# A change to a kernel

A Trainium2 kernel in Tile for eight cores. Each change is traced through the code before it is run; then its result is given, and at the end why.

## The inputs

From the reference program:

~~~python
D_MODEL = 1024
BATCH = 1
SEQ = 512
DEPTH = 1
HEAD_DIM = 64
FOX_HEADS = 4
FOX_W = FOX_HEADS * HEAD_DIM
CONV_W = 256
CONV_K = 3
MLSTM_HEADS = 4
MLSTM_W = MLSTM_HEADS * HEAD_DIM
MLSTM_CHUNK = 64
SWA_Q_HEADS = 8
SWA_KV_HEADS = 2
SWA_W = SWA_Q_HEADS * HEAD_DIM
SWA_KV_W = SWA_KV_HEADS * HEAD_DIM
WINDOW = 128
Q_BLOCK = 128
REL_BUCKETS = 32
REL_MAX_DIST = 128
N_BRANCH = 4
D_FF = -(-8 * D_MODEL // (3 * 256)) * 256
EPS = 1e-6
SPLIT_SIZES = (FOX_W, FOX_W, FOX_W, FOX_HEADS,
               CONV_W, CONV_W, CONV_W,
               MLSTM_W, MLSTM_W, MLSTM_W, MLSTM_HEADS, MLSTM_HEADS, MLSTM_W,
               SWA_W, SWA_KV_W, SWA_KV_W,
               N_BRANCH * D_MODEL)
IN_COLS = sum(SPLIT_SIZES)
kernel_name = 'hybrid_fox_conv_mlstm_swa_block'
_drawn_inputs = setup_float32
def setup_float32(seed: int = 0) -> dict:
    key = jax.random.key(0)
    ks = jax.random.split(key, 24)
    def nrm(k, shape, scale):
        return jax.random.normal(k, shape, jnp.float32) * scale
    return {
        'x': nrm(ks[0], (BATCH, SEQ, D_MODEL), 1.0),
        'rel_bias': nrm(ks[1], (REL_BUCKETS, SWA_Q_HEADS), 0.5),
        'attn_norm': 1.0 + nrm(ks[2], (DEPTH, D_MODEL), 0.05),
        'w_in': nrm(ks[3], (DEPTH, D_MODEL, IN_COLS), D_MODEL ** -0.5),
        'fox_f_bias': 3.0 + nrm(ks[4], (DEPTH, FOX_HEADS), 1.0),
        'fox_q_gain': 1.0 + nrm(ks[5], (DEPTH, HEAD_DIM), 0.05),
        'fox_k_gain': 1.0 + nrm(ks[6], (DEPTH, HEAD_DIM), 0.05),
        'conv_w': nrm(ks[7], (DEPTH, CONV_K, CONV_W), CONV_K ** -0.5),
        'mlstm_i_bias': nrm(ks[8], (DEPTH, MLSTM_HEADS), 0.1),
        'mlstm_f_bias': 4.0 + nrm(ks[9], (DEPTH, MLSTM_HEADS), 1.0),
        'mlstm_h_gain': 1.0 + nrm(ks[10], (DEPTH, MLSTM_W), 0.05),
        'swa_q_gain': 1.0 + nrm(ks[11], (DEPTH, HEAD_DIM), 0.05),
        'swa_k_gain': 1.0 + nrm(ks[12], (DEPTH, HEAD_DIM), 0.05),
        'swa_sinks': nrm(ks[13], (DEPTH, SWA_Q_HEADS), 1.0),
        'w_fox_out': nrm(ks[14], (DEPTH, FOX_W, D_MODEL), FOX_W ** -0.5),
        'w_conv_out': nrm(ks[15], (DEPTH, CONV_W, D_MODEL), CONV_W ** -0.5),
        'w_mlstm_out': nrm(ks[16], (DEPTH, MLSTM_W, D_MODEL), MLSTM_W ** -0.5),
        'w_swa_out': nrm(ks[17], (DEPTH, SWA_W, D_MODEL), SWA_W ** -0.5),
        'w_merge_out': nrm(ks[18], (DEPTH, D_MODEL, D_MODEL), D_MODEL ** -0.5),
        'ffn_norm': 1.0 + nrm(ks[19], (DEPTH, D_MODEL), 0.05),
        'w_gate': nrm(ks[20], (DEPTH, D_MODEL, D_FF), D_MODEL ** -0.5),
        'w_up': nrm(ks[21], (DEPTH, D_MODEL, D_FF), D_MODEL ** -0.5),
        'w_down': nrm(ks[22], (DEPTH, D_FF, D_MODEL), D_FF ** -0.5),
    }
def setup_float32(seed=0):
    import zlib
    import numpy as np
    out = dict(_drawn_inputs(seed))
    spreads = {}
    factors = {'fox_q_gain': 7.141,
     'fox_k_gain': 7.031,
     'mlstm_i_bias': 64.0,
     'mlstm_h_gain': 4.112,
     'swa_q_gain': 8.0,
     'swa_k_gain': 8.0,
     'swa_sinks': 200.0,
     'rel_bias': 3.178}
    for name, (base, spread) in spreads.items():
        noise = np.random.default_rng([zlib.crc32(name.encode()), seed]).standard_normal(out[name].shape)
        drawn = base * np.exp(spread * noise) if base else spread * noise
        out[name] = __import__('jax').numpy.asarray(drawn.astype(out[name].dtype))
    for name, factor in factors.items():
        out[name] = (out[name] * factor).astype(out[name].dtype)
    return out
def setup_inputs():
    return {k: jnp.asarray(v).astype(jnp.bfloat16) for k, v in setup_float32(0).items()}
~~~

## The kernel

This version passes the check below. Parts that the changes do not touch are left out, as marked.

~~~python
import math
import numpy as np
import ml_dtypes
from concourse import mybir, bass
BF = mybir.dt.bfloat16
F32 = mybir.dt.float32
ALU = mybir.AluOpType
ACT = mybir.ActivationFunctionType
AX = mybir.AxisListType
ALL8 = ("core_a", "core_b", "hbm")
NEG = -30000.0
EPS = 1e-6
CHUNKS = [[0, 1], [2, 3]]
def input_shard_spec():
    col = (None, None, ALL8)
    return {
        "w_fox_out": col, "w_conv_out": col, "w_mlstm_out": col, "w_swa_out": col,
        "w_merge_out": col, "w_gate": col, "w_up": col, "w_down": col,
        "conv_w": col, "ffn_norm": (None, ALL8),
        "mlstm_h_gain": (None, ALL8), "swa_sinks": (None, ALL8), "rel_bias": (None, ALL8),
    }
def _bucket(dist):
    n = np.maximum(dist, 0)
    nf = np.maximum(n, 1).astype(np.float32)
# ... lines 25 to 50 stand in the diff
        wp = es.enter_context(tc.sbuf_pool(name="w", bufs=1))
        sp = es.enter_context(tc.sbuf_pool(name="s", bufs=1))
# ... lines 53 to 86 stand in the diff
        def wcols(dst, off, eng=None):
            (eng or nc.sync).dma_start(out=dst, in_=w_in[:, :, bass.ds(off, dst.shape[-1])], allow_slow_non_contiguous=True)
        h = nc.s_assert_within(pid >> 1, 0, 3)
        kv = nc.s_assert_within(pid >> 2, 0, 1)
# ... lines 91 to 93 left out
        lb = wp.tile([128, 3], BF, name="lb")
        for j, nm in enumerate(("fox_f_bias", "mlstm_i_bias", "mlstm_f_bias")):
            nc.sync.dma_start(out=lb[:, j:j + 1], in_=ins[nm][0:1, bass.ds(h, 1)].to_broadcast([128, 1]))
        wcols(W1[:, :, 0:64], h * 64)
# ... lines 98 to 119 stand in the diff
        other = nc.s_assert_within(h * 128 - pid * 32 + 32, 0, 224)
        wcols(W2[:, :, 128:160], other + 2052)
        wcols(W2[:, :, 160:224], h * 64 + 1540)
        wcols(W2[:, :, 224:288], h * 64 + 1796)
# ... lines 124 to 129 stand in the diff
        nc.sync.dma_start(out=xo[:], in_=xs[:, :, bass.ds(pid * 128, 128)])
        WO = wp.tile([128, 10, 128], BF, name="WO")
        gi = 0
        for nm, ng in (("w_fox_out", 2), ("w_conv_out", 2), ("w_mlstm_out", 2), ("w_swa_out", 4)):
            wr = ins[nm][0].rearrange("(r g p) n -> g r p n", r=8, p=16)
# ... lines 135 to 140 stand in the diff
        nc.sync.dma_start(out=WF[:, :, 0, :], in_=ins["w_gate"][0].rearrange("(t p) n -> p t n", p=128))
        nc.sync.dma_start(out=WF[:, :, 1, :], in_=ins["w_up"][0].rearrange("(t p) n -> p t n", p=128))
# ... lines 143 to 152 stand in the diff
        nhalf = wp.tile([128, 16], F32, name="nhalf")
# ... lines 154 to 184 stand in the diff
        xn = st([128, 4, 1024], BF, "xn")
        lg = st([128, 4, 3], F32, "lg")
        qkf = st([128, 4, 2, 66], BF, "qkf")
        qks = st([128, 4, 2, 64], BF, "qks")
        nc.vector.memset(qkf[:, :, 0, 64:66], 1.0)
        VF = st([128, 4, 33], BF, "VF")
        VSM = st([128, 4, 2, 65], BF, "VSM")
        nc.gpsimd.memset(VF[:, :, 32:33], 1.0)
# ... lines 193 to 196 left out
        cb = st([128, 4, 32], F32, "cb")
        czw = st([128, 4, 3, 32], BF, "czw")
        lf = st([128, 4, 2], F32, "lf")
# ... lines 200 to 205 stand in the diff
        kTs = st([64, 512], BF, "kTs")
        mqT = st([64, 512], BF, "mqT")
        mkT = st([64, 512], BF, "mkT")
        junk = st([128, 1024], BF, "junk")
        def xnorm(t):
            r = rstd[:, t:t + 1]
            nc.scalar.activation(out=junk[:], in_=x[:, t, :], func=ACT.Square, accum_out=ssx[:, t:t + 1])
            nc.vector.tensor_scalar(out=r, in0=ssx[:, t:t + 1], scalar1=1.0 / 1024, scalar2=EPS, op0=ALU.mult, op1=ALU.add)
            powm(r, r)
            nc.vector.scalar_tensor_tensor(out=xn[:, t, :], in0=x[:, t, :], scalar=r, in1=gat[:], op0=ALU.mult, op1=ALU.mult)
        def transp(t):
            px = ps([128, 8, 128], BF)
            for k in range(8):
                nc.tensor.transpose(px[:, k, :], xn[:, t, k * 128:(k + 1) * 128], I)
            nc.scalar.copy(out=xT[:, :, t * 128:(t + 1) * 128], in_=px[:])
# ... lines 221 to 226 left out
        def tsl(ch):
            return slice(ch[0], ch[-1] + 1)
        def csl(ch):
            return slice(ch[0] * 128, (ch[-1] + 1) * 128)
        def proj1(ch):
            p = proj(ch, W1, 259)
            T = tsl(ch)
            nc.vector.tensor_tensor(out=lg[:, T, :], in0=p[:, :, 256:259], in1=lb[:].unsqueeze(1).to_broadcast([128, 2, 3]), op=ALU.add)
            for j, t in enumerate(ch):
                pv = p[:, j, 0:256].rearrange("p (a b) -> p a b", a=4)
# ... lines 237 to 243 left out
                nc.vector.tensor_tensor(out=qkf[:, t, :, 0:64], in0=pv[:, 0:2, :], in1=rq[:, 0:2].unsqueeze(2).to_broadcast([128, 2, 64]), op=ALU.mult)
                nc.vector.tensor_tensor(out=qks[:, t, :, :], in0=pv[:, 2:4, :], in1=rq[:, 2:4].unsqueeze(2).to_broadcast([128, 2, 64]), op=ALU.mult)
        def logsig():
            src = lg[:, :, 0:3:2]
            e = st([128, 4, 2], F32, "lse")
            nc.vector.scalar_tensor_tensor(out=e[:], in0=src, scalar=-1.0, in1=src, op0=ALU.mult, op1=ALU.min)
            nc.scalar.activation(out=e[:], in_=e[:], func=ACT.Exp)
            nc.scalar.activation(out=e[:], in_=e[:], func=ACT.Ln, bias=epsb[:, 1:2])
            nc.vector.scalar_tensor_tensor(out=lf[:], in0=src, scalar=0.0, in1=e[:], op0=ALU.min, op1=ALU.subtract)
            nc.vector.tensor_copy(out=lfh[:, :, 0, :], in_=lf[:])
            nc.vector.tensor_tensor(out=lfh[:, :, 1, :], in0=lf[:], in1=lfh[:, :, 0, :], op=ALU.subtract)
        def cums():
            pc = ps([128, 4, 2])
            for t in range(4):
                for u in range(t + 1):
                    for v in range(2):
                        nc.tensor.matmul(pc[:, t, :], lhsT=TRI if u == t else ONE, rhs=lfh[:, u, v, :], start=u == 0 and v == 0, stop=u == t and v == 1)
# ... lines 261 to 267 stand in the diff
            for i, t in enumerate(ch):
                for j in range(2):
                    nc.tensor.transpose(p[0:64, 2 + j, i, :], qks[:, t, j, :], I)
            for i, t in enumerate(ch):
                for j in range(2):
                    nc.tensor.transpose(p[:, j, i, :], qkf[:, t, j, :], I)
            nc.vector.tensor_scalar(out=qTs[:, C], in0=p[0:64, 2, :, :], scalar1=qg[0:64, 1:2], scalar2=None, op0=ALU.mult)
            nc.scalar.copy(out=kTs[:, C], in_=p[0:64, 3, :, :])
            nc.vector.tensor_scalar(out=qTf[:, C], in0=p[:, 0, :, :], scalar1=qg[:, 0:1], scalar2=None, op0=ALU.mult)
            nc.scalar.copy(out=kTf[:, C], in_=p[:, 1, :, :])
        def proj2(ch):
            p = proj(ch, W2, 416)
            T, C = tsl(ch), csl(ch)
            nc.scalar.copy(out=mqk[:, T, :], in_=p[:, :, 160:288])
            nc.scalar.copy(out=VF[:, T, 0:32], in_=p[:, :, 0:32])
            nc.vector.tensor_copy(out=VSM[:, T, :, 0:64], in_=p[:, :, 32:160].rearrange("p t (a b) -> p t a b", a=2))
            cc = rp.tile([128, 2, 32], F32, name="cc")
            nc.scalar.copy(out=cc[:], in_=p[:, :, 384:416])
            nc.vector.tensor_tensor(out=cz[:, T, :], in0=p[:, :, 320:352], in1=cc[:], op=ALU.mult)
            nc.scalar.copy(out=cb[:, T, :], in_=p[:, :, 352:384])
            nc.scalar.activation(out=tmo[:, T, :], in_=p[:, :, 288:320], func=ACT.Tanh, scale=0.5)
            nc.gpsimd.tensor_scalar(out=tmo[:, T, :], in0=tmo[:, T, :], scalar1=0.5, scalar2=0.5, op0=ALU.mult, op1=ALU.add)
            for t in ch:
                nc.gpsimd.tensor_tensor(out=czw[:, t, :, :], in0=cw[:], in1=cz[:, t, :].unsqueeze(1).to_broadcast([128, 3, 32]), op=ALU.mult)
            pt = ps([64, 2, 2, 128], BF)
            for i, t in enumerate(ch):
                for j in range(2):
                    nc.tensor.transpose(pt[:, j, i, :], mqk[:, t, j * 64:(j + 1) * 64], I)
            nc.vector.tensor_scalar(out=mqT[:, C], in0=pt[:, 0, :, :], scalar1=0.125, scalar2=None, op0=ALU.mult)
# ... lines 297 to 311 stand in the diff
            g = st([128, 4], F32, "mng")
            nc.vector.tensor_tensor(out=g[:], in0=pn[:], in1=B_n[:], op=ALU.add)
            nc.scalar.activation(out=Mn[:], in_=g[:], func=ACT.Exp)
# ... lines 315 to 334 stand in the diff
        hx = []
        hxa = []
        aT = []
        aTa = []
        ob = []
        oba = []
        for ci, ch in enumerate(CHUNKS):
            n = len(ch)
            hx.append(st([128, n * 130], BF, f"hx{ci}"))
            hxa.append(st([128, 8, n * 130], BF, f"hxa{ci}"))
        for t in range(4):
            aT.append(st([128, 3, 128], BF, f"aT{t}"))
# ... lines 347 to 355 stand in the diff
                nc.tensor.matmul(p1[:], lhsT=qTf[:, c], rhs=kTf[:, 0:n], start=True, stop=False)
# ... lines 357 to 378 stand in the diff
                if t == 0:
                    nc.tensor.matmul(p1[:, 0, 0, :], lhsT=I, rhs=NG, start=False, stop=False)
                    nc.tensor.matmul(p1[:, 0, 1, :], lhsT=qTs[:, 0:128], rhs=kTs[:, 0:128], start=False, stop=False)
                else:
                    nc.tensor.matmul(p1[:, j, :, :], lhsT=qTs[:, t * 128:(t + 1) * 128], rhs=kTs[:, (t - 1) * 128:(t + 1) * 128], start=False, stop=j == 1)
            m = rp.tile([128, 2], F32, name="sm")
            nc.vector.tensor_reduce(out=m[:], in_=p1[:], axis=AX.XY, op=ALU.max)
            mb = rp.tile([128, 2], BF, name="smb")
            nc.vector.tensor_scalar(out=mb[:], in0=m[:], scalar1=sinkf[:], scalar2=None, op0=ALU.max)
            dg = rp.tile([128, 2, 128], BF, name="sdg")
# ... lines 389 to 394 stand in the diff
                for b in range(2):
                    u = t - 1 + b
                    if u < 0:
                        nc.tensor.matmul(p2[:, j, b, :], lhsT=I, rhs=NG, start=False, stop=False)
                    else:
                        nc.tensor.matmul(p2[:, j, b, :], lhsT=kTs[:, u * 128:(u + 1) * 128], rhs=qTs[:, t * 128:(t + 1) * 128], start=False, stop=False)
            for j in range(2):
# ... lines 402 to 408 stand in the diff
                    nc.tensor.matmul(po[:, j, :], lhsT=pt[:, j, b, :], rhs=VSM[:, t - 1 + b, 0, :], start=b == b0, stop=b == 1)
            rd = rp.tile([128, 2], F32, name="srd")
# ... lines 411 to 420 stand in the diff
                    t0 = max(s, lo)
                    n = (hi - t0) * 128
                    segs.append((s, t0, off, n))
                    off += n
                pe = ps([128, off])
                for i, (s, t0, o, n) in enumerate(segs):
                    nc.tensor.matmul(pe[:, o:o + n], lhsT=ONE[0:1, :], rhs=Mrow[:, t0 * 128:hi * 128], start=i == 0, stop=i == 1 and s0 < lo)
                if s0 >= lo:
                    for i, (s, t0, o, n) in enumerate(segs):
                        nc.tensor.matmul(pe[:, o:o + 128], lhsT=I, rhs=MKT, start=False, stop=i == 1)
                de = rp.tile([128, 512], BF, name="mde")
                for s, t0, o, n in segs:
                    nc.scalar.activation(out=de[:, o:o + n], in_=pe[:, o:o + n], func=ACT.Exp, bias=a_n[:, s:s + 1])
# ... lines 434 to 444 stand in the diff
                    nc.tensor.matmul(po[:, j, :], lhsT=w[:, o + (t - t0) * 128:o + (t - t0 + 1) * 128], rhs=VSM[:, s, 1, :], start=s == 0, stop=s == t)
            sq = rp.tile([128, 2, 64], F32, name="msq")
            nc.scalar.activation(out=sq[:], in_=po[:, :, 0:64], func=ACT.Square)
            d = rp.tile([128, 4, 2], F32, name="md")
            r = d[:, 1, :]
            nc.vector.scalar_tensor_tensor(out=d[:, 0, :], in0=po[:, :, 64], scalar=-1.0, in1=Mn[:, T], op0=ALU.mult, op1=ALU.max)
            nc.vector.tensor_tensor(out=d[:, 0, :], in0=po[:, :, 64], in1=d[:, 0, :], op=ALU.max)
            nc.vector.reciprocal(out=r, in_=d[:, 0, :])
            nc.vector.tensor_reduce(out=d[:, 2, :], in_=sq[:], axis=AX.X, op=ALU.add)
            nc.vector.scalar_tensor_tensor(out=d[:, 2, :], in0=d[:, 2, :], scalar=1.0 / 64, in1=r, op0=ALU.mult, op1=ALU.mult)
            nc.vector.tensor_tensor(out=d[:, 2, :], in0=d[:, 2, :], in1=r, op=ALU.mult)
            nc.vector.tensor_scalar(out=d[:, 2, :], in0=d[:, 2, :], scalar1=EPS, scalar2=None, op0=ALU.add)
            powm(d[:, 3, :], d[:, 2, :])
            nc.vector.tensor_tensor(out=d[:, 3, :], in0=d[:, 3, :], in1=r, op=ALU.mult)
            th = rp.tile([128, 2, 32], F32, name="mth")
# ... lines 460 to 480 stand in the diff
            nc.scalar.activation(out=gt[:, tsl(ch), :], in_=p[:], func=ACT.Tanh, scale=0.5)
        xoT = st([128, 512], BF, "xoT")
        x2T = st([128, 512], F32, "x2T")
        def xown():
            p = ps([128, 4, 128], BF)
            for t in range(4):
                nc.tensor.transpose(p[:, t, :], xo[:, t, :], I)
            nc.vector.tensor_copy(out=xoT[:], in_=p[:].rearrange("p a b -> p (a b)"))
# ... lines 489 to 501 stand in the diff
        def resid(ci, ch):
            n = len(ch) * 128
            c = slice(ch[0] * 128, ch[0] * 128 + n)
            p = ps([128, n])
            for r in range(8):
                nc.tensor.matmul(p[:], lhsT=WM[:, r, :], rhs=mTa[:, r, c], start=r == 0, stop=r == 7)
            nc.vector.scalar_tensor_tensor(out=x2T[:, c], in0=p[:], scalar=0.5, in1=xoT[:, c], op0=ALU.mult, op1=ALU.add)
            nc.vector.tensor_scalar(out=hx[ci][:, 0:n], in0=x2T[:, c], scalar1=fgf[:], scalar2=None, op0=ALU.mult)
            sq = rp.tile([128, 256], F32, name="x2sq")
            nc.scalar.activation(out=sq[:, 0:n], in_=x2T[:, c], func=ACT.Square)
            pq = ps([128, len(ch)])
            for j in range(len(ch)):
                nc.tensor.matmul(pq[:, j:j + 1], lhsT=sq[:, j * 128:(j + 1) * 128], rhs=ONEF, start=True, stop=True)
            hi = hx[ci][:, n:n + len(ch)]
            nc.vector.tensor_copy(out=hi, in_=pq[:])
            nc.vector.tensor_tensor(out=hx[ci][:, n + len(ch):n + 2 * len(ch)], in0=pq[:], in1=hi, op=ALU.subtract)
# ... lines 518 to 523 left out
            s = rp.tile([128, 4], F32, name="s2")
# ... lines 525 to 529 left out
        def ffn(ci, j, t):
            pg2 = psa([128, 2, 512])
            pgu = [pg2[:, 0, 0:352], pg2[:, 1, 0:352]]
            for i in range(2):
                for r in range(8):
                    nc.tensor.matmul(pgu[i], lhsT=hxa[ci][:, r, j * 128:(j + 1) * 128], rhs=WF[:, r, i, :], start=r == 0, stop=r == 7)
            th = rp.tile([128, 352], BF, name="fth")
            nc.scalar.activation(out=th[:], in_=pgu[0], func=ACT.Tanh, scale=hr2[:, t:t + 1])
            sg = rp.tile([128, 352], F32, name="fsg")
            nc.vector.scalar_tensor_tensor(out=sg[:], in0=th[:], scalar=1.0, in1=pgu[0], op0=ALU.add, op1=ALU.mult)
            ac = rp.tile([128, 352], BF, name="fac")
            nc.vector.scalar_tensor_tensor(out=ac[:], in0=sg[:], scalar=rr2[:, t:t + 1], in1=pgu[1], op0=ALU.mult, op1=ALU.mult)
            p = ps([128, 3, 128], BF)
            for k in range(3):
                w = 96 if k == 2 else 128
                nc.tensor.transpose(p[0:w, k, :], ac[:, k * 128:k * 128 + w], I)
            nc.vector.tensor_copy(out=aT[t][:, 0:2, :], in_=p[:, 0:2, :])
            nc.scalar.copy(out=aT[t][0:96, 2, :], in_=p[0:96, 2, :])
        def down(t):
            c = slice(t * 128, (t + 1) * 128)
# ... lines 550 to 574 stand in the diff
                C = csl(ch)
                for t in ch:
                    merge(t)
                send(mTa[:, :, C], mT[:, C], repeat="R p f -> S p R f")
            for ci, ch in enumerate(CHUNKS):
                resid(ci, ch)
                send(hxa[ci][:], hx[ci][:], repeat="R p f -> S p R f")
            for ci, ch in enumerate(CHUNKS):
                ffnorm(ci, ch)
            def fin(t):
                down(t)
                send(oba[t][:], ob[t][:], repeat="R p f -> S p R f")
                nc.sync.dma_start(out=outs[0][0, t * 128:(t + 1) * 128, :], in_=oba[t][:].rearrange("p r f -> p (r f)"))
# ... lines 588 to 596 stand in the diff
~~~

## The check

Each version is built for the chip and then run in the instruction-level simulator with its race detector on. The run must end, and the outputs must be finite and agree with the reference within bounds. A version can fail by a data race, a semaphore race, a deadlock, NaN or inf, wrong values, a read of memory that it has not written, or a refusal by the build. The simulator fills memory that was never written with NaN and refuses most reads of bytes that still belong to an earlier tile. Tile gives a tile its slot at its first write; tiles of one tag take their slots in the order in which the code first writes them, while other ready work may be reordered; a deadlock over slots is found when the kernel is built.

## Change 1, to the kernel above

~~~diff
--- before.py
+++ after.py
@@ -25,26 +25,14 @@
     large = 16 + (np.log(nf / np.float32(16)) / np.float32(math.log(8.0)) * np.float32(16)).astype(np.int32)
     return np.where(n < 16, n, np.minimum(large, 31))
 def _tables():
-    p = np.arange(128)
-    ident = np.eye(128, dtype=np.float32)
-    mask = np.where(p[None, :] <= p[:, None], 0.0, NEG)
-    s0, s1, s2 = ident, np.eye(128, k=1), np.eye(128, k=2)
-    b1 = np.zeros((128, 128)); b1[127, 0] = 1
-    b2 = np.zeros((128, 128)); b2[126, 0] = 1; b2[127, 1] = 1
-    big = np.concatenate([ident, mask, mask.T, np.ones((128, 128)), s1, s2, b1, b2, np.triu(np.ones((128, 128))),
-                          -ident, np.full((128, 128), NEG)], 1)
-    f32 = np.concatenate([ident, np.ones((128, 128))], 1).astype(np.float32)
     oh = np.zeros((33, 2, 512), np.float32)
     for j in range(512):
         for a, d in ((0, j - 128), (1, 256 - j)):
             oh[_bucket(d) if 0 <= d < 128 else 32, a, j] = 1
-    return big.astype(ml_dtypes.bfloat16), f32, oh.astype(ml_dtypes.bfloat16)
+    return oh.astype(ml_dtypes.bfloat16)
 def kernel(tc, ins, outs):
     nc = tc.nc
-    big_np, f32_np, oh_np = _tables()
-    big_d = nc.inline_tensor(big_np, name="big_c")
-    f32_d = nc.inline_tensor(f32_np, name="f32_c")
-    oh_d = nc.inline_tensor(oh_np, name="oh_c")
+    oh_d = nc.inline_tensor(_tables(), name="oh_c")
     w_in = ins["w_in"][0].rearrange("(t p) d -> p t d", p=128)
     from contextlib import ExitStack
     with ExitStack() as es:
@@ -53,34 +41,49 @@
         rp = es.enter_context(tc.sbuf_pool(name="r", bufs=3))
         dp = es.enter_context(tc.tile_pool(name="d", bufs=1, space=bass.MemoryType.DRAM))
         pa = es.enter_context(tc.tile_pool(name="pa", bufs=2, space=bass.MemoryType.PSUM))
-        pb = es.enter_context(tc.tile_pool(name="pb", bufs=4, space=bass.MemoryType.PSUM))
+        pb = es.enter_context(tc.tile_pool(name="pb", bufs=3, space=bass.MemoryType.PSUM))
+        pc_ = es.enter_context(tc.tile_pool(name="pc", bufs=1, space=bass.MemoryType.PSUM))
         def ps(shape, dtype=F32):
             return pb.tile(shape, dtype, tag="ps", name="ps")
         def psa(shape, dtype=F32):
             return pa.tile(shape, dtype, tag="psa", name="psa")
+        def po_ps(shape, dtype=F32):
+            return pc_.tile(shape, dtype, tag="po", name="po")
         def st(shape, dtype=BF, name="t"):
             return sp.tile(shape, dtype, name=name)
         x = st([128, 4, 1024], BF, "x")
         xs = ins["x"][0].rearrange("(t p) d -> p t d", p=128)
-        big = wp.tile([128, 11, 128], BF, name="big")
-        f32c = wp.tile([128, 2, 128], F32, name="f32c")
         oh = wp.tile([33, 2, 512], BF, name="oh")
+        garow = wp.tile([1, 1024], BF, name="garow")
         gat = wp.tile([128, 1024], BF, name="gat")
         W1 = wp.tile([128, 8, 259], BF, name="W1")
         W2 = wp.tile([128, 8, 416], BF, name="W2")
         WG = wp.tile([128, 8, 512], BF, name="WG")
         nc.sync.dma_start(out=x[:, 0, :], in_=xs[:, 0, :])
         nc.scalar.dma_start(out=x[:, 1, :], in_=xs[:, 1, :])
+        CN = wp.tile([128, 11, 128], BF, name="CN")
+        IFt = wp.tile([128, 128], F32, name="IFt")
+        ONEFt = wp.tile([128, 1], F32, name="ONEFt")
+        I, MK, MKT, ONE = CN[:, 0, :], CN[:, 1, :], CN[:, 2, :], CN[:, 3, :]
+        S1, S2, B1, B2 = CN[:, 4, :], CN[:, 5, :], CN[:, 6, :], CN[:, 7, :]
+        TRI, NI, NG = CN[:, 8, :], CN[:, 9, :], CN[:, 10, :]
+        IF, ONEF = IFt[:], ONEFt[:]
         warm = wp.tile([128, 1], F32, name="warm")
+        wz = wp.tile([128, 512], BF, name="wz")
+        nc.vector.memset(wz[:], 0.0)
         nc.vector.memset(warm[:], 0.0)
         nc.scalar.activation(out=warm[:], in_=warm[:], func=ACT.Exp)
-        wz = wp.tile([128, 512], BF, name="wz")
-        nc.vector.memset(wz[:], 0.0)
-        pwz = ps([128, 512])
+        Z = wz[:, 0:128]
+        nc.vector.memset(ONE, 1.0)
+        nc.vector.memset(NG, NEG)
+        nc.vector.memset(ONEF, 1.0)
+        def sel(out, in_, base, cm, step, op, fill):
+            nc.gpsimd.affine_select(out=out, in_=in_, pattern=[[step, 128]], compare_op=op, fill=fill, base=base, channel_multiplier=cm)
+        sel(I, Z, 0, 1, -1, ALU.not_equal, 1.0)
+        pwz = po_ps([128, 512])
         for _ in range(11):
-            nc.tensor.matmul(pwz[:], lhsT=wz[:, 0:128], rhs=wz[:], start=True, stop=True)
-        nc.scalar.dma_start(out=big[:], in_=big_d[:].rearrange("p (a b) -> p a b", a=11))
-        nc.scalar.dma_start(out=gat[:], in_=ins["attn_norm"][0:1, :].to_broadcast([128, 1024]))
+            nc.tensor.matmul(pwz[:], lhsT=Z, rhs=wz[:], start=True, stop=True)
+        nc.scalar.dma_start(out=garow[:], in_=ins["attn_norm"][0:1, :])
         nc.sync.dma_start(out=x[:, 2, :], in_=xs[:, 2, :])
         nc.scalar.dma_start(out=x[:, 3, :], in_=xs[:, 3, :])
         pid = nc.sync.partition_id()
@@ -98,22 +101,17 @@
         wcols(W1[:, :, 64:128], h * 64 + 256)
         wcols(W1[:, :, 128:192], pid * 64 + 2572)
         wcols(W1[:, :, 192:256], kv * 64 + 3084)
-        nc.sync.dma_start(out=f32c[:], in_=f32_d[:].rearrange("p (a b) -> p a b", a=2))
-        nc.gpsimd.dma_start(out=oh[:], in_=oh_d[:])
+        gn = wp.tile([64, 5], BF, name="gn")
+        for j, nm in enumerate(("fox_q_gain", "fox_k_gain", "swa_q_gain", "swa_k_gain")):
+            nc.sync.dma_start(out=gn[:, j:j + 1], in_=ins[nm].rearrange("a p -> p a"))
+        nc.sync.dma_start(out=oh[:], in_=oh_d[:])
         rel = wp.tile([33, 1], BF, name="rel")
-        nc.gpsimd.dma_start(out=rel[0:32, :], in_=ins["rel_bias"][:, :])
+        nc.sync.dma_start(out=rel[0:32, :], in_=ins["rel_bias"][:, :])
         nc.vector.memset(rel[32:33, :], NEG)
         sink = wp.tile([128, 1], BF, name="sink")
-        nc.gpsimd.dma_start(out=sink[:], in_=ins["swa_sinks"][0:1, :].to_broadcast([128, 1]))
-        gn = wp.tile([64, 5], BF, name="gn")
-        for j, nm in enumerate(("fox_q_gain", "fox_k_gain", "swa_q_gain", "swa_k_gain")):
-            nc.gpsimd.dma_start(out=gn[:, j:j + 1], in_=ins[nm].rearrange("a p -> p a"))
-        hg = wp.tile([32, 1], BF, name="hg")
-        nc.gpsimd.dma_start(out=hg[:], in_=ins["mlstm_h_gain"].rearrange("a p -> p a"))
+        hg = wp.tile([80, 2], BF, name="hg")
         fg = wp.tile([128, 1], BF, name="fg")
-        nc.gpsimd.dma_start(out=fg[:], in_=ins["ffn_norm"].rearrange("a p -> p a"))
         cw = wp.tile([128, 3, 32], BF, name="cw")
-        nc.gpsimd.dma_start(out=cw[:], in_=ins["conv_w"][0:1].to_broadcast([128, 3, 32]))
         wcols(W2[:, :, 0:32], pid * 32 + 512)
         wcols(W2[:, :, 32:96], kv * 64 + 3212)
         wcols(W2[:, :, 96:128], pid * 32 + 2052)
@@ -124,6 +122,11 @@
         wcols(W2[:, :, 288:320], pid * 32 + 2316)
         for j in range(3):
             wcols(W2[:, :, 320 + 32 * j:352 + 32 * j], pid * 32 + (772 + 256 * j))
+        nc.sync.dma_start(out=cw[:], in_=ins["conv_w"][0:1].to_broadcast([128, 3, 32]))
+        nc.sync.dma_start(out=sink[:], in_=ins["swa_sinks"][0:1, :].to_broadcast([128, 1]))
+        nc.gpsimd.memset(hg[:], 1.0)
+        nc.sync.dma_start(out=hg[64:80, 0:1], in_=ins["mlstm_h_gain"][:, 0:16].rearrange("a p -> p a"))
+        nc.sync.dma_start(out=hg[0:16, 1:2], in_=ins["mlstm_h_gain"][:, 16:32].rearrange("a p -> p a"))
         for b in range(4):
             wcols(WG[:, :, b * 128:(b + 1) * 128], pid * 128 + (3340 + 1024 * b))
         xo = wp.tile([128, 4, 128], BF, name="xo")
@@ -135,6 +138,7 @@
             for g in range(ng):
                 nc.sync.dma_start(out=WO[:, gi, :], in_=wr[g])
                 gi += 1
+        nc.sync.dma_start(out=fg[:], in_=ins["ffn_norm"].rearrange("a p -> p a"))
         WM = wp.tile([128, 8, 128], BF, name="WM")
         nc.sync.dma_start(out=WM[:], in_=ins["w_merge_out"][0].rearrange("(t p) n -> p t n", p=128))
         WF = wp.tile([128, 8, 2, 352], BF, name="WF")
@@ -143,10 +147,16 @@
         WD = wp.tile([128, 22, 128], BF, name="WD")
         for r in range(8):
             nc.sync.dma_start(out=WD[r * 16:(r + 1) * 16, :, :], in_=ins["w_down"][0, r * 352:(r + 1) * 352, :].rearrange("(g p) n -> p g n", p=16))
-        I, MK, MKT, ONE = big[:, 0, :], big[:, 1, :], big[:, 2, :], big[:, 3, :]
-        S1, S2, B1, B2 = big[:, 4, :], big[:, 5, :], big[:, 6, :], big[:, 7, :]
-        TRI, NI, NG = big[:, 8, :], big[:, 9, :], big[:, 10, :]
-        IF, ONEF = f32c[:, 0, :], f32c[:, 1, 0:1]
+        sel(TRI, ONE, 0, -1, 1, ALU.is_ge, 0.0)
+        sel(NI, Z, 0, 1, -1, ALU.not_equal, -1.0)
+        sel(MK, NG, -1, -1, 1, ALU.is_ge, 0.0)
+        sel(MKT, NG, -1, 1, -1, ALU.is_ge, 0.0)
+        sel(S1, Z, 1, 1, -1, ALU.not_equal, 1.0)
+        sel(S2, Z, 2, 1, -1, ALU.not_equal, 1.0)
+        sel(B1, Z, -127, 1, -1, ALU.not_equal, 1.0)
+        sel(B2, Z, -126, 1, -1, ALU.not_equal, 1.0)
+        nc.gpsimd.memset(IF, 0.0)
+        sel(IF, IF, 0, 1, -1, ALU.not_equal, 1.0)
         epsb = wp.tile([128, 2], F32, name="epsb")
         nc.vector.memset(epsb[:, 0:1], EPS)
         nc.vector.memset(epsb[:, 1:2], 1.0)
@@ -154,31 +164,10 @@
         nc.vector.memset(nhalf[:], -0.5)
         def powm(out, in_):
             nc.gpsimd.tensor_tensor(out=out, in0=in_, in1=nhalf[:, 0:in_.shape[-1]], op=ALU.pow)
-        qg = wp.tile([66, 2], F32, name="qg")
-        nc.vector.memset(qg[:], 1.0)
-        nc.vector.scalar_tensor_tensor(out=qg[0:64, 0:1], in0=gn[:, 0:1], scalar=0.125, in1=gn[:, 1:2], op0=ALU.mult, op1=ALU.mult)
-        nc.vector.scalar_tensor_tensor(out=qg[0:64, 1:2], in0=gn[:, 2:3], scalar=0.125, in1=gn[:, 3:4], op0=ALU.mult, op1=ALU.mult)
-        hgf = wp.tile([32, 1], F32, name="hgf")
-        nc.vector.tensor_copy(out=hgf[:], in_=hg[:])
-        fgf = wp.tile([128, 1], F32, name="fgf")
-        nc.vector.tensor_copy(out=fgf[:], in_=fg[:])
-        sinkf = wp.tile([128, 1], F32, name="sinkf")
-        nc.vector.tensor_copy(out=sinkf[:], in_=sink[:])
-        toe = dp.tile([2, 128 * 512], BF, name="toe")
-        vrow = st([128, 2, 512], BF, "vrow")
-        relb = wp.tile([33, 128], BF, name="relb")
-        nc.vector.tensor_copy(out=relb[:], in_=rel[:].to_broadcast([33, 128]))
         for j in range(2):
-            pv = ps([128, 512])
-            nc.tensor.matmul(pv[:], lhsT=relb[:], rhs=oh[:, j, :], start=True, stop=True)
-            nc.vector.tensor_copy(out=vrow[:, j, :], in_=pv[:])
-            nc.gpsimd.dma_start(out=toe[j].rearrange("(p f) -> p f", f=512), in_=vrow[:, j, :])
-        TT = wp.tile([128, 2, 128], BF, name="TT")
-        TQ = wp.tile([128, 2, 128], BF, name="TQ")
-        for dst, j, offs in ((TT, 0, (256, 128)), (TQ, 1, (128, 256))):
-            skew = toe[j][0:128 * 511].rearrange("(p f) -> p f", f=511)
-            for blk in range(2):
-                nc.gpsimd.dma_start(out=dst[:, blk, :], in_=skew[:, offs[blk]:offs[blk] + 128])
+            pg = ps([128, 512])
+            nc.tensor.matmul(pg[:], lhsT=ONE[0:1, :], rhs=garow[:, j * 512:(j + 1) * 512], start=True, stop=True)
+            nc.vector.tensor_copy(out=gat[:, j * 512:(j + 1) * 512], in_=pg[:])
         ssx = st([128, 4], F32, "ssx")
         xT = st([128, 8, 512], BF, "xT")
         rstd = st([128, 4], F32, "rstd")
@@ -200,6 +189,7 @@
         lfh = st([128, 4, 2, 2], BF, "lfh")
         a_n = st([128, 4], F32, "a_n")
         B_n = st([128, 4], F32, "B_n")
+        na_n = st([128, 4], F32, "na_n")
         qTf = st([66, 512], BF, "qTf")
         kTf = st([66, 512], BF, "kTf")
         qTs = st([64, 512], BF, "qTs")
@@ -261,7 +251,8 @@
             nc.vector.tensor_scalar(out=qkf[:, :, 1, 64], in0=pc[:, :, 0], scalar1=-1.0, scalar2=None, op0=ALU.mult)
             nc.vector.scalar_tensor_tensor(out=qkf[:, :, 1, 65], in0=pc[:, :, 0], scalar=-1.0, in1=qkf[:, :, 1, 64], op0=ALU.mult, op1=ALU.subtract)
             nc.vector.tensor_scalar(out=B_n[:], in0=pc[:, :, 1], scalar1=-1.0, scalar2=None, op0=ALU.mult)
-            nc.vector.tensor_tensor(out=a_n[:], in0=lg[:, :, 1], in1=pc[:, :, 1], op=ALU.subtract)
+            nc.vector.tensor_tensor(out=na_n[:], in0=pc[:, :, 1], in1=lg[:, :, 1], op=ALU.subtract)
+            nc.vector.tensor_scalar(out=a_n[:], in0=na_n[:], scalar1=-1.0, scalar2=None, op0=ALU.mult)
         def qkT(ch):
             C = csl(ch)
             p = ps([66, 4, 2, 128], BF)
@@ -297,15 +288,13 @@
             nc.scalar.copy(out=mkT[:, C], in_=pt[:, 1, :, :])
         Mrow = st([1, 512], BF, "Mrow")
         Mn = st([128, 4], F32, "Mn")
+        zrow = st([1, 512], BF, "zrow")
+        nc.gpsimd.memset(zrow[:], 0.0)
         def mrow():
             pr = ps([1, 512])
             for t in range(4):
-                nc.tensor.transpose(pr[:, t * 128:(t + 1) * 128], a_n[:, t:t + 1], IF)
-            ar = st([1, 512], F32, "ar")
-            nc.vector.tensor_copy(out=ar[:], in_=pr[:])
-            mr = st([1, 512], F32, "mr")
-            nc.vector.tensor_tensor_scan(out=mr[:], data0=ar[:], data1=ar[:], initial=0.0, op0=ALU.max, op1=ALU.max)
-            nc.vector.tensor_scalar(out=Mrow[:], in0=mr[:], scalar1=-1.0, scalar2=None, op0=ALU.mult)
+                nc.tensor.transpose(pr[:, t * 128:(t + 1) * 128], na_n[:, t:t + 1], IF)
+            nc.vector.tensor_tensor_scan(out=Mrow[:], data0=pr[:], data1=zrow[:], initial=0.0, op0=ALU.min, op1=ALU.min)
             pn = ps([128, 4])
             for t in range(4):
                 nc.tensor.matmul(pn[:, t:t + 1], lhsT=Mrow[:, t * 128:(t + 1) * 128], rhs=ONE[0:1, 0:1], start=True, stop=True)
@@ -315,20 +304,46 @@
         for t in range(4):
             xnorm(t)
             transp(t)
+            pwz = po_ps([128, 512])
+            for _ in range(3):
+                nc.tensor.matmul(pwz[:], lhsT=I, rhs=xn[:, t, 0:512], start=True, stop=True)
         for ch in CHUNKS:
             proj1(ch)
+        qg = wp.tile([66, 2], F32, name="qg")
+        nc.vector.memset(qg[:], 1.0)
+        nc.vector.scalar_tensor_tensor(out=qg[0:64, 0:1], in0=gn[:, 0:1], scalar=0.125, in1=gn[:, 1:2], op0=ALU.mult, op1=ALU.mult)
+        nc.vector.scalar_tensor_tensor(out=qg[0:64, 1:2], in0=gn[:, 2:3], scalar=0.125, in1=gn[:, 3:4], op0=ALU.mult, op1=ALU.mult)
         logsig()
         cums()
+        toe = dp.tile([2, 128 * 512], BF, name="toe")
+        vrow = st([128, 2, 512], BF, "vrow")
+        relb = wp.tile([33, 128], BF, name="relb")
+        nc.vector.tensor_copy(out=relb[:], in_=rel[:].to_broadcast([33, 128]))
+        for j in range(2):
+            pv = ps([128, 512])
+            nc.tensor.matmul(pv[:], lhsT=relb[:], rhs=oh[:, j, :], start=True, stop=True)
+            nc.vector.tensor_copy(out=vrow[:, j, :], in_=pv[:])
+            nc.scalar.dma_start(out=toe[j].rearrange("(p f) -> p f", f=512), in_=vrow[:, j, :])
+        TT = wp.tile([128, 2, 128], BF, name="TT")
+        TQ = wp.tile([128, 2, 128], BF, name="TQ")
+        for dst, j, offs in ((TT, 0, (256, 128)), (TQ, 1, (128, 256))):
+            skew = toe[j][0:128 * 511].rearrange("(p f) -> p f", f=511)
+            for blk in range(2):
+                nc.scalar.dma_start(out=dst[:, blk, :], in_=skew[:, offs[blk]:offs[blk] + 128])
         for ch in CHUNKS:
             qkT(ch)
+        proj2(CHUNKS[0])
         mrow()
-        for ch in CHUNKS:
-            proj2(ch)
+        proj2(CHUNKS[1])
+        hgf = wp.tile([80, 2], F32, name="hgf")
+        nc.vector.tensor_copy(out=hgf[:], in_=hg[:])
+        fgf = wp.tile([128, 1], F32, name="fgf")
+        nc.vector.tensor_copy(out=fgf[:], in_=fg[:])
+        sinkf = wp.tile([128, 1], F32, name="sinkf")
+        nc.vector.tensor_copy(out=sinkf[:], in_=sink[:])
         ynat = st([128, 4, 160], BF, "ynat")
-        yT = st([96, 512], BF, "yT")
-        yTs = st([64, 512], BF, "yTs")
-        y6 = st([128, 6, 512], BF, "y6")
-        y4 = st([128, 4, 512], BF, "y4")
+        yT = {ch[0]: st([80, 2, 256], BF, f"yT{ch[0]}") for ch in CHUNKS}
+        ya = {ch[0]: st([128, 5, 2, 256], BF, f"ya{ch[0]}") for ch in CHUNKS}
         mT = st([128, 512], BF, "mT")
         mTa = st([128, 8, 512], BF, "mTa")
         nck = len(CHUNKS)
@@ -347,9 +362,9 @@
             aTa.append(st([128, 22, 128], BF, f"aTa{t}"))
             ob.append(st([128, 128], BF, f"ob{t}"))
             oba.append(st([128, 8, 128], BF, f"oba{t}"))
-        def fox(ch):
-            po = ps([128, 2, 33])
-            for j, t in enumerate(ch):
+        PO, FD, SD, FP, SP_ = {}, {}, {}, {}, {}
+        def att1(ch):
+            for t in ch:
                 n = (t + 1) * 128
                 c = slice(t * 128, n)
                 p1 = ps([128, n])
@@ -357,22 +372,9 @@
                 nc.tensor.matmul(p1[:, c], lhsT=I, rhs=MK, start=False, stop=True)
                 m = rp.tile([128, 1], BF, name="fm")
                 nc.vector.tensor_reduce(out=m[:], in_=p1[:], axis=AX.X, op=ALU.max)
-                dg = rp.tile([128, 128], BF, name="fdg")
+                dg = rp.tile([128, 128], BF, name="fdg", bufs=4)
                 nc.vector.tensor_tensor(out=dg[:], in0=NI, in1=m[:].to_broadcast([128, 128]), op=ALU.mult)
-                p2 = ps([128, t + 1, 128])
-                nc.tensor.matmul(p2[:], lhsT=ONE, rhs=dg[:].unsqueeze(1).to_broadcast([128, t + 1, 128]), start=True, stop=False)
-                for u in range(t + 1):
-                    nc.tensor.matmul(p2[:, u, :], lhsT=kTf[:, u * 128:(u + 1) * 128], rhs=qTf[:, c], start=False, stop=False)
-                nc.tensor.matmul(p2[:, t, :], lhsT=I, rhs=MKT, start=False, stop=True)
-                pt = rp.tile([128, 4, 128], BF, name="fpt")
-                nc.scalar.activation(out=pt[:, 0:t + 1, :], in_=p2[:], func=ACT.Exp)
-                for u in range(t + 1):
-                    nc.tensor.matmul(po[:, j, :], lhsT=pt[:, u, :], rhs=VF[:, u, :], start=u == 0, stop=u == t)
-            rd = rp.tile([128, 2], F32, name="frd")
-            nc.vector.reciprocal(out=rd[:], in_=po[:, :, 32])
-            nc.vector.tensor_tensor(out=ynat[:, tsl(ch), 0:32], in0=po[:, :, 0:32], in1=rd[:].unsqueeze(2).to_broadcast([128, 2, 32]), op=ALU.mult)
-        def swa(ch):
-            C, T = csl(ch), tsl(ch)
+                FD[t] = dg
             p1 = ps([128, 2, 2, 128])
             nc.tensor.matmul(p1[:], lhsT=I, rhs=TQ[:].unsqueeze(1).to_broadcast([128, 2, 2, 128]), start=True, stop=False)
             for j, t in enumerate(ch):
@@ -389,6 +391,19 @@
             nc.vector.tensor_tensor(out=dg[:], in0=NI.unsqueeze(1).to_broadcast([128, 2, 128]), in1=mb[:].unsqueeze(2).to_broadcast([128, 2, 128]), op=ALU.mult)
             es = rp.tile([128, 2], F32, name="ses")
             nc.scalar.activation(out=es[:], in_=mb[:], func=ACT.Exp, scale=-1.0, bias=sinkf[:])
+            SD[ch[0]] = (dg, es)
+        def att2(ch):
+            for t in ch:
+                c = slice(t * 128, (t + 1) * 128)
+                p2 = ps([128, t + 1, 128])
+                nc.tensor.matmul(p2[:], lhsT=ONE, rhs=FD[t][:].unsqueeze(1).to_broadcast([128, t + 1, 128]), start=True, stop=False)
+                for u in range(t + 1):
+                    nc.tensor.matmul(p2[:, u, :], lhsT=kTf[:, u * 128:(u + 1) * 128], rhs=qTf[:, c], start=False, stop=False)
+                nc.tensor.matmul(p2[:, t, :], lhsT=I, rhs=MKT, start=False, stop=True)
+                pt = rp.tile([128, 4, 128], BF, name="fpt", bufs=4)
+                nc.scalar.activation(out=pt[:, 0:t + 1, :], in_=p2[:], func=ACT.Exp)
+                FP[t] = pt
+            dg, es = SD[ch[0]]
             p2 = ps([128, 2, 2, 128])
             nc.tensor.matmul(p2[:], lhsT=I, rhs=TT[:].unsqueeze(1).to_broadcast([128, 2, 2, 128]), start=True, stop=False)
             for j, t in enumerate(ch):
@@ -402,7 +417,21 @@
                 nc.tensor.matmul(p2[:, j, :, :], lhsT=ONE, rhs=dg[:, j, :].unsqueeze(1).to_broadcast([128, 2, 128]), start=False, stop=j == 1)
             pt = rp.tile([128, 2, 2, 128], BF, name="spt")
             nc.scalar.activation(out=pt[:], in_=p2[:], func=ACT.Exp)
-            po = ps([128, 2, 65])
+            SP_[ch[0]] = pt
+        def att3(ch):
+            T = tsl(ch)
+            pall = po_ps([128, 2, 4, 65])
+            PO[ch[0]] = pall
+            po = pall[:, :, 0, 0:33]
+            for j, t in enumerate(ch):
+                for u in range(t + 1):
+                    nc.tensor.matmul(po[:, j, :], lhsT=FP[t][:, u, :], rhs=VF[:, u, :], start=u == 0, stop=u == t)
+            rd = rp.tile([128, 2], F32, name="frd")
+            nc.vector.reciprocal(out=rd[:], in_=po[:, :, 32])
+            nc.vector.tensor_tensor(out=ynat[:, T, 0:32], in0=po[:, :, 0:32], in1=rd[:].unsqueeze(2).to_broadcast([128, 2, 32]), op=ALU.mult)
+            po = pall[:, :, 1, :]
+            pt = SP_[ch[0]]
+            dg, es = SD[ch[0]]
             for j, t in enumerate(ch):
                 b0 = 1 if t == 0 else 0
                 for b in range(b0, 2):
@@ -411,10 +440,10 @@
             nc.vector.tensor_tensor(out=rd[:], in0=po[:, :, 64], in1=es[:], op=ALU.add)
             nc.vector.reciprocal(out=rd[:], in_=rd[:])
             nc.vector.tensor_tensor(out=ynat[:, T, 96:160], in0=po[:, :, 0:64], in1=rd[:].unsqueeze(2).to_broadcast([128, 2, 64]), op=ALU.mult)
-        def mlstm(ch):
+        WTS = {}
+        def ml1(ch):
             lo, hi = ch[0], ch[-1] + 1
-            T = tsl(ch)
-            wts = {}
+            wts = WTS[lo] = {}
             for s0 in range(0, hi, 2):
                 segs, off = [], 0
                 for s in (s0, s0 + 1):
@@ -434,11 +463,14 @@
                 pq = ps([128, off])
                 for s, t0, o, n in segs:
                     nc.tensor.matmul(pq[:, o:o + n], lhsT=mkT[:, s * 128:(s + 1) * 128], rhs=mqT[:, t0 * 128:hi * 128], start=True, stop=True)
-                w = rp.tile([128, 512], BF, name="mw")
+                w = rp.tile([128, 512], BF, name="mw", bufs=4)
                 nc.vector.tensor_tensor(out=w[:, 0:off], in0=pq[:], in1=de[:, 0:off], op=ALU.mult)
                 for s, t0, o, n in segs:
                     wts[s] = (w, t0, o)
-            po = ps([128, 2, 65])
+        def ml2(ch):
+            T = tsl(ch)
+            wts = WTS[ch[0]]
+            po = PO[ch[0]][:, :, 2, :]
             for j, t in enumerate(ch):
                 for s in range(t + 1):
                     w, t0, o = wts[s]
@@ -460,21 +492,20 @@
             nc.vector.tensor_tensor(out=th[:], in0=po[:, :, 0:32], in1=tmo[:, T, :], op=ALU.mult)
             nc.vector.tensor_tensor(out=ynat[:, T, 64:96], in0=th[:], in1=d[:, 3, :].unsqueeze(2).to_broadcast([128, 2, 32]), op=ALU.mult)
         def conv(ch):
-            po = ps([128, 2, 32])
+            po = PO[ch[0]][:, :, 3, 0:32]
             for j, t in enumerate(ch):
                 ops = [(I, t, 2), (S1, t, 1), (S2, t, 0)] + ([(B1, t - 1, 1), (B2, t - 1, 0)] if t else [])
                 for i, (m, u, k) in enumerate(ops):
                     nc.tensor.matmul(po[:, j, :], lhsT=m, rhs=czw[:, u, k, :], start=i == 0, stop=i == len(ops) - 1)
-            nc.vector.tensor_tensor(out=ynat[:, tsl(ch), 32:64], in0=po[:], in1=cb[:, tsl(ch), :], op=ALU.mult)
+            nc.vector.tensor_tensor(out=ynat[:, tsl(ch), 32:64], in0=po, in1=cb[:, tsl(ch), :], op=ALU.mult)
         def yout(ch):
             C = csl(ch)
-            p = ps([96, 2, 2, 128], BF)
-            for j, t in enumerate(ch):
-                nc.tensor.transpose(p[:, 0, j, :], ynat[:, t, 0:96], I)
-                nc.tensor.transpose(p[0:64, 1, j, :], ynat[:, t, 96:160], I)
-            nc.vector.tensor_copy(out=yT[0:64, C], in_=p[0:64, 0, :, :])
-            nc.vector.tensor_scalar(out=yT[64:96, C], in0=p[64:96, 0, :, :], scalar1=hgf[:], scalar2=None, op0=ALU.mult)
-            nc.scalar.copy(out=yTs[:, C], in_=p[0:64, 1, :, :])
+            p = ps([80, 2, 2, 128], BF)
+            for k in range(2):
+                for j, t in enumerate(ch):
+                    nc.tensor.transpose(p[:, k, j, :], ynat[:, t, k * 80:(k + 1) * 80], I)
+            nc.vector.tensor_scalar(out=yT[ch[0]][:, 0, :], in0=p[:, 0, :, :], scalar1=hgf[:, 0:1], scalar2=None, op0=ALU.mult)
+            nc.scalar.activation(out=yT[ch[0]][:, 1, :], in_=p[:, 1, :, :], func=ACT.Copy, scale=hgf[:, 1:2])
         gt = st([128, 4, 512], BF, "gt")
         def gates(ch):
             p = proj(ch, WG, 512)
@@ -489,13 +520,14 @@
         def merge(t):
             c = slice(t * 128, (t + 1) * 128)
             p = ps([128, 4, 128])
-            srcs = [(0, y6, 0, 0), (0, y6, 1, 1), (1, y6, 2, 2), (1, y6, 3, 3), (2, y6, 4, 4), (2, y6, 5, 5),
-                    (3, y4, 0, 6), (3, y4, 1, 7), (3, y4, 2, 8), (3, y4, 3, 9)]
-            for i, (b, y, g, w) in enumerate(srcs):
-                nc.tensor.matmul(p[:, b, :], lhsT=y[:, g, c], rhs=WO[:, w, :], start=i == 0 or srcs[i - 1][0] != b, stop=i == 9 or srcs[i + 1][0] != b)
+            y = ya[t // 2 * 2]
+            f = slice(t % 2 * 128, t % 2 * 128 + 128)
+            for i in range(10):
+                b = min(i // 2, 3)
+                nc.tensor.matmul(p[:, b, :], lhsT=y[:, i % 5, i // 5, f], rhs=WO[:, i, :], start=i in (0, 2, 4, 6), stop=i in (1, 3, 5, 9))
             pr = rp.tile([128, 512], BF, name="pr")
             nc.vector.scalar_tensor_tensor(out=pr[:], in0=gt[:, t, :], scalar=1.0, in1=p[:].rearrange("p a b -> p (a b)"), op0=ALU.add, op1=ALU.mult)
-            pm = ps([128, 128])
+            pm = po_ps([128, 128])
             for b in range(4):
                 nc.tensor.matmul(pm[:], lhsT=pr[:, b * 128:(b + 1) * 128], rhs=I, start=b == 0, stop=b == 3)
             nc.scalar.copy(out=mT[:, c], in_=pm[:])
@@ -550,25 +582,35 @@
             p = ps([128, 128])
             nc.tensor.matmul(p[:], lhsT=x2T[:, c], rhs=IF, start=True, stop=False)
             for g in range(22):
-                nc.tensor.matmul(p[:], lhsT=aTa[t][:, g, :], rhs=WD[:, g, :], start=False, stop=g == 21)
+                sl = g if g >= 16 else g % 8 * 2 + g // 8
+                nc.tensor.matmul(p[:], lhsT=aTa[t][:, sl, :], rhs=WD[:, g, :], start=False, stop=g == 21)
             nc.vector.tensor_copy(out=ob[t][:], in_=p[:])
         xown()
         with tc.collective(replica_groups=[list(range(8))], sems=4 * nck + 16,
-                           shared_outs=[y6[:], y4[:], mTa[:]] + [a[:] for a in hxa + aTa + oba]) as cc:
+                           shared_outs=[mTa[:]] + [a[:] for a in hxa + aTa + oba + list(ya.values())]) as cc:
             sems = list(cc.sems)
             def send(dst, src, **kw):
                 s = sems.pop(0)
                 inc = cc.remote_dma_broadcast_einops(dst, src, remote_sem=s, **kw)
                 cc.wait_inc(s, inc, acquire=[dst])
-            for ch in CHUNKS:
-                C = csl(ch)
-                fox(ch)
-                swa(ch)
-                conv(ch)
-                mlstm(ch)
+            c0, c1 = CHUNKS
+            def ysend(ch):
                 yout(ch)
-                send(y6[:, :, C], yT[:, C], repeat="R (g p) f -> S (R p) g f", sizes={"p": 16})
-                send(y4[:, :, C], yTs[:, C], repeat="R (g p) f -> S (R p) g f", sizes={"p": 16})
+                send(ya[ch[0]][:], yT[ch[0]][:], repeat="R (g p) k f -> S (R p) g (k f)" if False else "R (g p) k f -> S (R p) g k f", sizes={"p": 16})
+            att1(c0)
+            att2(c0)
+            ml1(c0)
+            att1(c1)
+            att3(c0)
+            conv(c0)
+            ml2(c0)
+            ysend(c0)
+            att2(c1)
+            ml1(c1)
+            att3(c1)
+            conv(c1)
+            ml2(c1)
+            ysend(c1)
             for ch in CHUNKS:
                 gates(ch)
             for ch in CHUNKS:
@@ -588,9 +630,8 @@
             for ci, ch in enumerate(CHUNKS):
                 for j, t in enumerate(ch):
                     ffn(ci, j, t)
-                    for k in range(3):
-                        w = 96 if k == 2 else 128
-                        send(aTa[t][:, 8 * k:8 * k + w // 16, :], aT[t][0:w, k, :], repeat="R (g p) f -> S (R p) g f", sizes={"p": 16})
-                    if t:
-                        fin(t - 1)
+                    send(aTa[t][:, 0:16, :].rearrange("q (g k) f -> q g k f", k=2), aT[t][:, 0:2, :], repeat="R (g p) k f -> S (R p) g k f", sizes={"p": 16})
+                    send(aTa[t][:, 16:22, :], aT[t][0:96, 2, :], repeat="R (g p) f -> S (R p) g f", sizes={"p": 16})
+            for t in range(3):
+                fin(t)
             fin(3)
~~~

### Trace

1. Hunks, in the diff's order.
- `_tables` keeps only `oh`; the DRAM constants `big_d` and `f32_d` go.
- PSUM pools: `pb` goes from 4 to 3 bufs; new pool `pc` (bufs=1), tag `po`, helper `po_ps`.
- `CN`, `IFt`, `ONEFt` replace `big`, `f32c`; memsets and `affine_select` fill them; the warm-up `pwz` moves to tag `po`; `gat` is to come from `garow`.
- Small loads move to `nc.sync`; `hg` becomes [80, 2].
- The other masks are selected on GpSimd; `gat` is built by a matmul through `pg`.
- `na_n` is added; `mrow` scans PSUM directly with `min`; warm matmuls are added after each `transp`; `toe`, `TT`, `TQ` are set up later.
- `yT`, `ya` become per-chunk dicts.
- `fox`/`swa`/`mlstm` split into `att1/2/3`, `ml1/2`; `pall` is `po_ps([128, 2, 4, 65])`, shared by four branches.
- `yout` uses two 80-row transposes; `merge` reads `ya`; `pm` goes to tag `po`.
- `down` permutes slots; the sends are regrouped; the `fin` calls move to the end.

2. Constants. Is each mask the old one? `affine_select` keeps `in_` where base + cm·p + step·f satisfies the comparison, else `fill`. MK: -1 - p + f >= 0 keeps NEG for f > p, 0 otherwise; the old mask was 0 for f <= p. MKT: -1 + p - f >= 0 keeps NEG for p > f, its transpose. TRI: f - p >= 0 keeps 1, as `np.triu`. S1: 1 + p - f is zero at f = p+1, filled with 1, as `eye(k=1)`. S2 is zero at f = p+2. B1: p - 127 - f is zero only at (127,0). B2: p - 126 - f is zero at (126,0) and (127,1). NI fills -1 on the diagonal. The values match, all operands are in SBUF, and each source (`wz`, `ONE`, `NG`) has its memset earlier in the code.

3. `gat`: each half `pg` is [128,512] fp32, 2048 bytes, one bank. `lhsT=ONE[0:1, :]` is K=1 and M=128, and `garow[:, j*512:(j+1)*512]` has N=512. Times one, bf16 in and bf16 out, exact. `garow` is loaded by the scalar DMA printed before it. Closed.

4. `hg`: features 64..95 of `ynat` are mLSTM. With 80 columns per transpose, k=0 row 64..79 is feature 64..79, and k=1 row 0..15 is feature 80..95. `hg[64:80, 0:1]` takes gains 0:16 and `hg[0:16, 1:2]` takes 16:32; the rest is 1.0 by memset before the two DMAs. It agrees.

5. `mrow`: the old row was -(running max of a, from 0), and the new one is the running min of -a from 0; the two are equal. `data0=pr[:]` is the only PSUM input and `data1=zrow[:]` is SBUF, which keeps to the Trainium skill's PSUM page rule of at most one PSUM tensor input for a Vector instruction. `zrow` zeros cannot change the min, since the scan starts at 0. The scan writes `Mrow` in bf16 in SBUF. Closed.

6. PSUM budget. The three pools are entered on one `ExitStack`, so all are held together. The page on PSUM gives 16 KiB per partition, 8 banks of 2048 bytes.
- `pa`: 2 bufs, tag `psa`. `ffn` has `pg2 = psa([128, 2, 512])` in fp32: 2·512·4 = 4096 bytes, two banks. Pool: 8192 bytes, 4 banks.
- `pb`: 3 bufs, tag `ps`. The largest printed include `pv = ps([128, 512])` at 2048 bytes and `p = ps([66, 4, 2, 128], BF)`, 1024·2 = 2048. Pool: 6144 bytes, 3 banks.
- `pc`: 1 buf, tag `po`. `pwz` is 512·4 = 2048, and `pm` is 512. `pall = po_ps([128, 2, 4, 65])` with default `dtype=F32`: 2·4·65 = 520 elements, 2080 bytes.

7. Question: does 2080 bytes fit where one bank remains? Slots of a tag are sized to its largest tile, and PSUM tiles are padded to whole banks. So the `po` slot takes two banks, 4096 bytes. Sum: 8192 + 6144 + 4096 = 18432 bytes, 9 banks, against 16384. Even with no padding: 8192 + 6144 + 2080 = 16416, which is 32 bytes over. The version before stood at 8192 + 4·2048 = 16384, exactly full, so nothing was spare and dropping one `pb` buffer freed just 2048.

8. Could the excess be unreal because the accesses stay low? The highest element used is in `conv`: j=1, k=3, column 31: 260 + 195 + 31 = 486, below 512. `ml2` ends at 260 + 130 + 64 = 454. The matmul outputs therefore stay in the first bank, but the allocation follows the shape passed to `tile`, and that is 520 elements. Nothing trims it. The finding stands.

9. Could `pa` be smaller? Only if `pg2` were not two banks, but `pgu = [pg2[:, 0, 0:352], pg2[:, 1, 0:352]]` uses both and `bufs=2` is unchanged. The body of `proj` is left out; it can only add to a slot, never shrink it.

10. Slot order on tag `po`: the initial `pwz`, four `pwz`, `pall` c0, `pall` c1, four `pm`. `pall` c0 is last read in `ml2(c0)`, before `att3(c1)` first writes its successor. No cycle appears. Within `pall`, groups run one after another (`att3`, `conv`, `ml2`) on disjoint columns; each group's `start` clears bits of the bank but not data, and each (j) group finishes before the next starts. Fine.

11. Slots in `rp`: `fdg` bufs=4. c0 takes 2 and c1 takes 2, all four live at most. `fpt` is the same. `sdg` and `ses` have two tiles of 3 bufs. `mw` with 4: c0 makes one tile (s0=0), c1 two (s0=0,2), three in total. No deadlock.

12. Index maps. `merge`: `y[:, i % 5, i // 5, f]` is feature block k·5+g = i, matching `WO[:, i, :]`: fox 0-1, conv 2-3, mLSTM 4-5, swa 6-9, with starts at 0,2,4,6 and stops at 1,3,5,9. `down`: view (g k) puts block k·8+g at slot 2g+k; g=9 gives 1·2+1 = 3, slot of k=1, g=1. g=21 gives 21. Correct.

13. Sends: four per-branch sends shrink to two for y; per t, two instead of three for aT. `sems=4 * nck + 16` is 24; used are 2 + 2 + 2 + 8 + 4 = 18. No shortage.

14. Weighing: values, order, slots of tags and semaphores hold up in the printed lines. The one fault is the PSUM total, 9 banks in 8, from `pall` being 520 fp32 words wide. It does not depend on any schedule and is met before anything runs. The forecast is that the pool allocation finds no PSUM space and the build stops.

Verdict before the run: the build refuses it (chance of passing: 4 in 100).

### Result

The version was refused by the build.

~~~text
ValueError: Not enough space for pool "pc" with 4 kb per partition, max_allocated=0 in MemoryType.PSUM. There was 1 banks left
Pool allocated at kernel.py:55
~~~

## Trying a fix

Steps 6 and 7 found it: pool `pc` asks for 4 kb because `pall` takes 2080 bytes, while `pa` and `pb` leave 1 bank. The four branches need 33, 65, 65 and 32 columns, so packing them in 195 per token tile cures the padding itself.

~~~diff
--- before.py
+++ after.py
@@ -421,7 +421,7 @@
         def att3(ch):
             T = tsl(ch)
-            pall = po_ps([128, 2, 4, 65])
+            pall = po_ps([128, 2, 195])
             PO[ch[0]] = pall
-            po = pall[:, :, 0, 0:33]
+            po = pall[:, :, 0:33]
             for j, t in enumerate(ch):
                 for u in range(t + 1):
@@ -430,5 +430,5 @@
             nc.vector.reciprocal(out=rd[:], in_=po[:, :, 32])
             nc.vector.tensor_tensor(out=ynat[:, T, 0:32], in0=po[:, :, 0:32], in1=rd[:].unsqueeze(2).to_broadcast([128, 2, 32]), op=ALU.mult)
-            po = pall[:, :, 1, :]
+            po = pall[:, :, 33:98]
             pt = SP_[ch[0]]
             dg, es = SD[ch[0]]
@@ -471,5 +471,5 @@
             T = tsl(ch)
             wts = WTS[ch[0]]
-            po = PO[ch[0]][:, :, 2, :]
+            po = PO[ch[0]][:, :, 98:163]
             for j, t in enumerate(ch):
                 for s in range(t + 1):
@@ -493,5 +493,5 @@
             nc.vector.tensor_tensor(out=ynat[:, T, 64:96], in0=th[:], in1=d[:, 3, :].unsqueeze(2).to_broadcast([128, 2, 32]), op=ALU.mult)
         def conv(ch):
-            po = PO[ch[0]][:, :, 3, 0:32]
+            po = PO[ch[0]][:, :, 163:195]
             for j, t in enumerate(ch):
                 ops = [(I, t, 2), (S1, t, 1), (S2, t, 0)] + ([(B1, t - 1, 1), (B2, t - 1, 0)] if t else [])
~~~

`pall` now has 390 fp32 words, 1560 bytes, so the largest `po` tile is `pwz` at 2048 bytes. The pools total 4 + 3 + 1 = 8 banks, exactly full. The four column ranges stay disjoint and their groups keep their order. The remaining risk is a second fault behind the refusal, in the new masks, the PSUM scan, the regrouped sends or the three `ps` slots; none shows in the printed lines. Chance of passing: 82 in 100.

The patched version passed the check.

The pass confirms that the two-bank `pall` was the whole obstacle to the build, and that no second fault which the check can see lay behind it. The patch cures the fault: the branches still share one `po` tile, on disjoint columns, and nothing of the change is given up. No other printed `po` tile exceeds a bank. The patched version was not run on a chip.

## Why change 1 failed

The rule that decides is the bank count: the Trainium skill's PSUM page gives 8 banks of 2 KiB per partition, and a pool is charged whole banks by the allocated shape, as the message shows.

Before the change each branch had its own `ps` tile. The widest, `[128, 2, 65]` in fp32, takes 520 bytes, so none of them could pass a bank.

On a chip. The build refuses this version, so no program exists and nothing reaches a chip.

The trace in hindsight. The forecast was right. Steps 6 and 7 decided it, and step 8 rightly separated the highest element used from the allocated shape.

Step 13 is false in the word "per-branch" of "four per-branch sends": the old code had two sends per chunk. `y6` carried fox, conv and mLSTM together, and `y4` carried swa; over two chunks that is four. Its total of 18 slots out of 24 stands.

Step 9 touched the left-out body of `proj`. The message settles that doubt, since 7 banks were held when `pc` was allocated.

The patched version keeps what step 8 saw, outputs within one bank, and makes the allocation agree: its highest element is 195 + 194 = 389.

To carry over. When a change packs several PSUM outputs into one tile, or splits a pool off, take the largest tile of each tag, multiply out its full allocated shape after the partition dimension in bytes, round it up to 2 KiB banks, multiply by `bufs`, and add up all tags of the pools held together against 8 banks. The elements actually written do not bound the allocation.
